# Hybrid layer: four token mixers, residual path and gated feed-forward network

A Trainium2 kernel in Tile, and a series of changes to it. Each change is traced through the code, then its result is given.

The kernel normalises the input, projects it in nine groups, runs four mixers (`dsa`, `pool`, `fox`, `ssd`), mixes their outputs, and ends with a gated feed-forward network and a down projection. Each fp32 weight tile of `queue`, and each activation it multiplies, is split into a high and a low F32R part, and `tile_matmuls` (in the down projection, `down`) sums three products of them in PSUM. `load` brings weights in on the sync queue, ScalarE makes the high parts, VectorE the low parts, and GpSimd helps with SBUF elementwise work. Statistics, mixers and the later `new_h`, `ffn_stats` and `residual` work are Python generators that `step` advances between matmul groups and `drain` runs to their end. Tagged pools with fixed `bufs` counts hand out slots, and the scheduler derives the semaphores from the accesses to each tile in program order.

## The inputs

The reference program's inputs, by name, type and shape:

~~~text
x: float32 [1, 256, 2048]
meta_tokens: float32 [16, 2048]
norm_mix_pre: float32 [1, 2048]
norm_mix_post: float32 [1, 2048]
norm_ffn_pre: float32 [1, 2048]
norm_ffn_post: float32 [1, 2048]
w_in: float32 [1, 2048, 4564]
ssd_conv_w: float32 [1, 4, 1024]
ssd_conv_b: float32 [1, 1024]
ssd_dt_bias: float32 [1, 8]
ssd_a_log: float32 [1, 8]
ssd_d: float32 [1, 8]
ssd_norm: float32 [1, 512]
pool_w: float32 [1, 4, 128, 128]
pool_scale: float32 [1, 512]
fox_f_bias: float32 [1, 8]
dsa_kv_norm: float32 [1, 128]
dsa_w_uk: float32 [1, 8, 128, 64]
dsa_w_uv: float32 [1, 8, 128, 64]
w_out: float32 [1, 2048, 2048]
ffn_w_gate: float32 [1, 2048, 5632]
ffn_w_up: float32 [1, 2048, 5632]
ffn_conv_w: float32 [1, 3, 5632]
ffn_conv_b: float32 [1, 5632]
ffn_w_down: float32 [1, 5632, 2048]
~~~

## The kernel

This version passes the check below. Parts that the changes do not touch are left out, as marked.

~~~python
from contextlib import ExitStack
import concourse.bass as bass
from concourse import mybir
from concourse._compat import with_exitstack
F32 = mybir.dt.float32
F32R = mybir.dt.float32r
AF = mybir.ActivationFunctionType
ALU = mybir.AluOpType
AX = mybir.AxisListType
P = 128
NMETA = 16
SEQ = 256
L = NMETA + SEQ
LQ = SEQ + 2
D = 2048
KT = D // P
FFN = 5632
FT = FFN // P
H = 8
HD = 64
EPS = 1e-6
TOPK = 64
STEPS = 2
PRE = 6
WARM = (11, 0, 0)
PIECES = (4, 2, 2, 2)
LATER = 1
BIG = 1e30
NOT_ADMISSIBLE = -3.0e38
TAKEN = -3.39e38
TAKEN_LIMIT = -3.2e38
SEG = ((0, 16), (16, 128), (144, 128))
SEGQ = ((0, 2), (2, 128), (130, 128))
C_GPRE, C_GPOST, C_GFFN = 0, 16, 32
C_CONVW, C_CONVB = 48, 80
C_SSDN, C_POOLS, C_KVN, C_DSKIP = 88, 92, 96, 97
C_FCW, C_FCB = 101, 101 + 3 * FT
C_MASK15 = C_FCB + FT
C_PARITY, C_MASK01, C_OWN = C_MASK15 + 1, C_MASK15 + 3, C_MASK15 + 5
NCOL = C_OWN + 8
C_SELFOX, C_SELSSD, C_SELTOK = 2 * P, 3 * P, 4 * P
NCST = 5 * P
W_IN_GROUPS = {
# ... lines 44 to 53 left out
G_IDX, G_DQ, G_XS, G_BC, G_FK, G_FQ, G_FV, G_Z, G_POOL = W_IN_GROUPS
ORDER = ("idx", "dq", "fk", "fq", "xs", "fv", "bc", "z", "pool")
NG = len(ORDER)
NARROW = (G_DQ, G_FQ, G_Z)
MIX_ROWS = {"dsa": 12, "fox": 8, "ssd": 0, "pool": 4}
MIX_ORDER = ("dsa", "pool", "fox", "ssd")
def bcast(ap, dims):
    return bass.AP(tensor=ap.tensor, offset=ap.offset, ap=[ap.ap[0], *dims])
@with_exitstack
def hybrid_layer(ctx: ExitStack, tc, t):
# ... lines 64 to 66 left out
    V = nc.vector
    G = nc.gpsimd
    const = ctx.enter_context(tc.tile_pool(name="const", bufs=1))
    wpool = ctx.enter_context(tc.tile_pool(name="wpool", bufs=1))
    dram = ctx.enter_context(tc.tile_pool(name="dram", bufs=1, space=bass.MemoryType.DRAM))
    pacc = ctx.enter_context(tc.tile_pool(name="pacc", bufs=4, space=bass.MemoryType.PSUM))
    pmix = ctx.enter_context(tc.tile_pool(name="pmix", bufs=4, space=bass.MemoryType.PSUM))
    pin = tc.keep_in_program_order
    def acc():
        return pacc.tile([P, 512], F32, tag="acc", name="acc")
    def mix_ps():
        return pmix.tile([P, 512], F32, tag="mx", name="mx")
    cols = const.tile([P, NCOL], F32, name="cols")
    rows = const.tile([P, 32], F32, name="rows")
    cst = const.tile([P, NCST], F32, name="cst")
    ident, upper = cst[:, 0:P], cst[:, P:2 * P]
    sel_fox, sel_ssd, sel_tok = (cst[0:16, c:c + P] for c in (C_SELFOX, C_SELSSD, C_SELTOK))
    ones = const.tile([P, P], F32, name="ones")
    V.memset(ones, 1.0)
    def col(c):
        return cols[:, c:c + 1]
    queue = []
# ... lines 89 to 92 left out
    NJ = FT // 4
    for j in range(NJ):
        queue += [t["w_gate"][4 * j + c] for c in range(4)]
        queue += [t["w_up"][4 * j + c] for c in range(4)]
# ... lines 97 to 99 left out
    def load(i):
        if i >= len(queue) or i in raws:
            return
        raws[i] = wpool.tile([P, 2048], F32, tag="raw", bufs=3, name="raw")
        n = PIECES[i] if i < 4 else 1
        for q in range(n):
            c = slice(2048 * q // n, 2048 * (q + 1) // n)
            if i < 3:
                k = slice(4 * q // n, 4 * (q + 1) // n)
                nc.sync.dma_start(xr[i][:, k, :], t["xT"][:, 4 * i + k.start:4 * i + k.stop, :])
            nc.sync.dma_start(raws[i][:, c], queue[i][:, c])
    def split_hi(i, half, n, pool=None):
        load(i)
        hi = (pool or wpool).tile([P, 1024], F32R, tag="whi", bufs=4, name="whi")
        lo = (pool or wpool).tile([P, 1024], F32R, tag="wlo", bufs=4, name="wlo")
        halves[i, half] = (hi, lo)
        steps = []
        for q in range(n):
            c = slice(1024 * q // n, 1024 * (q + 1) // n)
            src = raws[i][:, 1024 * half + c.start:1024 * half + c.stop]
            act(hi[:, c], src, AF.Copy)
            steps.append((lo[:, c], src, hi[:, c].bitcast(F32)))
        return iter(steps)
    def split_lo(steps, most=None):
        for _, (lo, src, hi) in zip(range(most or 16), steps):
            V.tensor_tensor(lo, src, hi, ALU.subtract)
    def split(i, half, pool=None):
        if i < len(queue):
            split_lo(split_hi(i, half, 2 if i == 0 else 1, pool))
    done = set()
    gens = []
    finished = set()
    def step(most=1):
        ran = 0
        for g in list(gens):
            if g[2] is not None and g[2] not in done:
                continue
            try:
                g[2] = next(g[1])
            except StopIteration:
                gens.remove(g)
                finished.add(g[0])
            ran += 1
            if ran == most:
                break
        return ran
    def drain(name):
        while name not in finished:
            assert step(), name
    state = {"next": 0}
    def tile_matmuls(accs, hi_lo, kts, n, feat, first, last, sub=None):
        i = state["next"]
        state["next"] += 1
        for half in range(2):
            if (i, half) not in halves:
                split(i, half)
        load(i + 1)
        load(i + 2)
        def pair(f, half, kk):
            hi, lo = halves[i, half]
            k = 2 * half + kk
            xh, xl = hi_lo(kts[k])
            c = slice(kk * 512 + f * P, kk * 512 + (f + 1) * P)
            st = first and k == 0
            en = last and k == 3
            mm(accs[f][:, :n], hi[:, c], xh, start=st, stop=False)
            mm(accs[f][:, :n], hi[:, c], xl, start=False, stop=False)
            mm(accs[f][:, :n], lo[:, c], xh, start=False, stop=en)
        for part in range(2):
            if (i + 1, part) not in halves:
                split(i + 1, part)
            if last:
                for f in (2 * part, 2 * part + 1):
                    for k in range(4):
                        pair(f, k // 2, k % 2)
            else:
                for kk in range(2):
                    for f in range(4):
                        pair(f, part, kk)
            step(STEPS)
        for half in range(2):
            del halves[i, half]
    def rstd_columns(small, sq, scale, segs, ps, meanwhile=None):
        n_seg, ng = len(segs), len(sq)
        order = [(g, j, i) for g in range(ng) for j in range(len(sq[g])) for i in (1, 2, 0)]
        for g, j, i in order:
            c0, n = segs[i]
            mm(ps[0:n, g * n_seg + i:g * n_seg + i + 1], sq[g][j][:, c0:c0 + n], ones[:, 0:1],
               start=(g, j, i) == order[0], stop=(j == len(sq[g]) - 1), skip_group_check=True)
        w = ng * n_seg
        v = small.tile([P, 4, 8], F32, tag="rs", bufs=2, name="rs")
        G.memset(v, 1.0)
        n0 = segs[0][1]
        pv = ps[:, 0:w].rearrange("p (g s) -> p g s", g=ng)
        vv = v[:, 0, 0:w].rearrange("p (g s) -> p g s", g=ng)
        V.tensor_scalar(vv[0:n0, :, 0:1], pv[0:n0, :, 0:1], scale, EPS, op0=ALU.mult, op1=ALU.add)
        V.tensor_scalar(vv[:, :, 1:n_seg], pv[:, :, 1:n_seg], scale, EPS, op0=ALU.mult, op1=ALU.add)
        rsqrt(v[:, 0, 0:w], v[:, 1, 0:w], v[:, 2, 0:w], v[:, 3, 0:w], meanwhile)
        return v[:, 2, 0:w]
    def rsqrt(v, s, y, z, meanwhile=None):
        pin(act(s, v, AF.Sqrt))
        if meanwhile:
            meanwhile()
        V.reciprocal(y, s)
        V.tensor_tensor(z, y, y, ALU.mult)
        V.scalar_tensor_tensor(z, z, -0.5, v, op0=ALU.mult, op1=ALU.mult)
        V.scalar_tensor_tensor(y, z, 1.5, y, op0=ALU.add, op1=ALU.mult)
    def rstd_spread(y, i, n, out):
        nc.tensor.transpose(out, y[0:n, i:i + 1].to_broadcast([n, P]), ident[0:n, 0:n])
    def rstd_rows(small, sq, scale, segs, out_rows):
        y = rstd_columns(small, sq, scale, segs, mix_ps())
        yield
        for g in range(len(sq)):
            ps2 = mix_ps()
            for i, (c0, n) in enumerate(segs):
                rstd_spread(y, g * len(segs) + i, n, ps2[:, c0:c0 + n])
            tot = segs[-1][0] + segs[-1][1]
            act(out_rows[g], ps2[:, 0:tot], AF.Copy)
    def run(gen):
        for _ in gen:
            pass
    mixers = ExitStack()
    M = mixers.enter_context(tc.tile_pool(name="mixers", bufs=1, side="left"))
    xst = ExitStack()
    X = xst.enter_context(tc.tile_pool(name="xsplit", bufs=1, side="right"))
    def q4(dt=F32, w=L, name="q4"):
        full = M.tile([P, 4, L], dt, tag="q4", bufs=10, name=name)
        if w == L:
            return full
        f = bcast(full, [[1, 4 * w]])
        return f.rearrange("p (a b) -> p a b", b=w)
    xh = X.tile([P, KT, L], F32R, name="xh")
    xl = X.tile([P, KT, L], F32R, name="xl")
    xr = [q4(name="xr") for _ in range(4)]
    nc.sync.dma_start(cols[:, 0:KT], t["cols"][:, 0:KT])
    root = const.tile([P, 1], F32, name="root")
    def root_table():
        pin(act(root, ones[:, 0:1], AF.Sqrt))
    root_table()
    def keep_warm(n):
        ps = mix_ps()
        for _ in range(n):
            mm(ps[:, 0:P], ones, ones, start=True, stop=True)
    keep_warm(WARM[0])
    for c in range(3):
        load(c)
    nc.sync.dma_start(xr[3], t["xT"][:, 12:16, :])
    nc.sync.dma_start(cst, t["consts"])
    G.dma_start(rows, bass.AP(tensor=t["rows"].tensor, offset=t["rows"].offset, ap=[[0, P], [1, 32]]))
    for c in range(4):
        for k in range(4 * c, 4 * c + 4):
            if c == 0 and k % 2 == 0:
                split(0, k // 2)
            act(xh[:, k, :], xr[c][:, k % 4, :], AF.Copy, scale=col(C_GPRE + k))
            V.scalar_tensor_tensor(xl[:, k, :], xr[c][:, k % 4, :], col(C_GPRE + k), xh[:, k, :].bitcast(F32),
                                   op0=ALU.mult, op1=ALU.subtract)
    rstd = M.tile([P, L], F32, tag="rstd", name="rstd")
    sqs = M.tile([P, 4, L], F32, tag="q4", bufs=10, name="sqs")
    def stats():
        for c in range(4):
            sq = q4(name="xsq")
            if c < 3:
                G.tensor_tensor(sq, xr[c], xr[c], ALU.mult)
            else:
                act(sq, xr[c], AF.Square)
            E = G if c < 3 else V
# ... lines 266 to 275 left out
    U = {}
    def project(g):
# ... lines 278 to 280 left out
        for c in range(4):
            tile_matmuls(accs, lambda k: (xh[:, k, o:L], xl[:, k, o:L]), list(range(4 * c, 4 * c + 4)), n,
                         True, c == 0, c == 3)
            if state["next"] == 4:
                nc.sync.dma_start(cols[:, KT:], t["cols"][:, KT:])
            if state["next"] == 7:
                load_small()
        drain("stats")
        if g == G_IDX:
            c_raw = M.tile([P, L], F32, tag="s272", bufs=6, name="c_raw")
            qi = M.tile([P, 2, L], F32, tag="qi", name="qi")
            ki = M.tile([P, L], F32, tag="s272", bufs=6, name="ki")
            misc = M.tile([HD, L], F32, tag="s272", bufs=6, name="misc")
            V.tensor_tensor(c_raw, accs[0][:, :L], rstd, ALU.mult)
            V.tensor_tensor(qi[:, 0, :], accs[1][:, :L], rstd, ALU.mult)
            V.tensor_tensor(qi[:, 1, :], accs[2][:, :L], rstd, ALU.mult)
            V.tensor_tensor(ki[0:HD], accs[3][0:HD, :L], rstd[0:HD], ALU.mult)
            V.tensor_tensor(ki[HD:P], accs[3][0:HD, :L], rstd[0:HD], ALU.mult)
            V.tensor_tensor(misc, accs[3][HD:P, :L], rstd[HD:P], ALU.mult)
            U[g] = (c_raw, qi, ki, misc)
        else:
            u = q4(w=n, name=f"u{g}")
            for f in range(4):
                V.tensor_tensor(u[:, f, :], accs[f][:, :n], rstd[:, o:L], ALU.mult)
            U[g] = u
        done.add(g)
    mixed = {}
    def mixed_out(name):
        mixed[name] = (q4(F32R, LQ, name="mh" + name), q4(F32R, LQ, name="ml" + name))
        return mixed[name]
    tok = {}
    drow = dram.tile([16, 400], F32, name="drow")
    def small_values():
        c_raw, qi, ki, misc = U[G_IDX]
        raw = M.tile([P, 3, 20], F32, tag="raw20", name="raw20")
        V.memset(raw, 0.0)
        ps = mix_ps()
        pv = ps[:, 0:192].rearrange("p (s c) -> p s c", c=64)
        for i, (c0, n) in enumerate(SEG):
            nc.tensor.transpose(pv[0:n, i, :], misc[:, c0:c0 + n], ident[0:HD, 0:HD])
        V.tensor_copy(raw[0:16, 0, :], pv[0:16, 0, 0:20])
        V.tensor_copy(raw[:, 1:3, :], pv[:, 1:3, 0:20])
        yield
        w = M.tile([P, 8, 3, 16], F32, tag="sp", name="sp")
# ... lines 325 to 346 left out
        wi = M.tile([P, 3, 4], F32, tag="wi", name="wi")
# ... lines 348 to 361 left out
        cum = M.tile([P, 56], F32, tag="cum", name="cum")
# ... lines 363 to 371 left out
        rsb = M.tile([16, 400], F32, tag="rsb", name="rsb")
# ... lines 373 to 382 left out
        b0 = M.tile([P, 19], F32, tag="fb0", name="fb0")
# ... lines 384 to 389 left out
        a0 = M.tile([P, 2, 9], F32, tag="a0", name="a0")
# ... lines 391 to 393 left out
        e0 = M.tile([P, LQ], F32, tag="e0", name="e0")
# ... lines 395 to 398 left out
    def drow_ap(row, colm, dims):
        return bass.AP(tensor=drow.tensor, offset=drow.offset + row * 400 + colm, ap=dims)
    own = bcast(cols[:, C_OWN:C_OWN + 8], [[1, 8], [0, HD]])
    def heads(ap):
        return ap.rearrange("p (h d) -> p h d", d=HD)
    def repeat(src, n, name):
        dst = M.tile([P, n, P], F32, tag="relu", name="rep" + name)
        for f in range(n):
            G.tensor_copy(dst[:, f, :].rearrange("p (h t) -> p h t", t=16), bcast(src(f), [[0, H], [1, 16]]))
        return dst
    def block_diagonal(name):
        return M.tile([P, 512], F32, tag="blk", bufs=2, name="blk" + name)
    def attention(name, q, k, v, blk, bias):
        mh, ml = mixed_out(name)
        for qt, nk in ((1, 144), (2, 272)):
            qc = SEGQ[qt][0]
            s, bias_of = bias(qt)
            nb = 2 if qt == 1 else 1
            for h0 in range(0, H, 2 * nb):
                for e in range(2):
                    ps = mix_ps()
                    r = slice(HD * e, HD * e + HD)
                    for j in range(nb):
                        mm(ps[:, j * nk:(j + 1) * nk], q[r, h0 // 2 + j, qc:qc + P], k[r, h0 // 2 + j, 0:nk],
                           start=True, stop=True)
                    V.scalar_tensor_tensor(s[:, h0 + e:h0 + 2 * nb:2, :],
                                           ps[:, 0:nb * nk].rearrange("p (a b) -> p a b", b=nk), 0.125,
                                           bias_of(h0 + e, nb), op0=ALU.mult, op1=ALU.add)
                yield
            st = M.tile([P, 3, 8], F32, tag="st", bufs=2, name="st")
# ... lines 429 to 434 left out
            sm = M.tile([P, P], F32, tag="p0", bufs=2, name="sm")
            V.tensor_copy(sm.rearrange("p (h k) -> p h k", k=16), s[:, :, 0:16])
            ps = mix_ps()
            nc.tensor.transpose(ps[:, 0:P], sm, ident)
            p0 = M.tile([P, P], F32, tag="p0", bufs=2, name="p0")
            act(p0, ps[:, 0:P], AF.Copy)
            pts = []
            for kt in range(1, qt + 1):
                pt = M.tile([P, H, P], F32, tag="pt", bufs=2, name="pt")
# ... lines 444 to 457 left out
            o = M.tile([P, H, HD], F32, tag="o", bufs=2, name="o")
# ... lines 459 to 467 left out
        qb = M.tile([P, 4, 32], F32, tag="p0", bufs=2, name="qb")
# ... lines 469 to 474 left out
        s0 = M.tile([P, 24], F32, tag="s0", bufs=2, name="s0")
# ... lines 476 to 488 left out
        p0 = M.tile([P, P], F32, tag="p0", bufs=2, name="p0m")
# ... lines 490 to 497 left out
        act(mh[:, :, 0:2], pv, AF.Copy)
        V.tensor_tensor(ml[:, :, 0:2], pv, mh[:, :, 0:2].bitcast(F32), ALU.subtract)
        done.add("mix_" + name)
    wuk = M.tile([P, 512], F32, tag="o", bufs=2, name="wuk")
    wuv = M.tile([P, 512], F32, tag="o", bufs=2, name="wuv")
    def dsa():
        c_raw, qi, ki, misc = U[G_IDX]
        sq = M.tile([P, L], F32, tag="s272", bufs=6, name="csq")
        act(sq, c_raw, AF.Square)
        cr = M.tile([P, L], F32, tag="s272", bufs=6, name="crstd")
        yield from rstd_rows(M, [[sq]], 1.0 / P, SEG, [cr])
        c = M.tile([P, L], F32, tag="s272", bufs=6, name="c")
        V.scalar_tensor_tensor(c, c_raw, col(C_KVN), cr, op0=ALU.mult, op1=ALU.mult)
        yield
        sel = {}
        for qt, nk in ((1, 144), (2, 272)):
            q0 = SEG[qt][0]
            nb = 2 if qt == 1 else 1
            sc = M.tile([P, nk], F32, tag=f"sel{qt}", name=f"sel{qt}")
            r = M.tile([P, 4, nk], F32, tag="relu", name="relu")
            for h0 in range(0, 4, 2 * nb):
                for e in range(2):
                    ps = mix_ps()
                    rr = slice(HD * e, HD * e + HD)
                    for j in range(nb):
                        mm(ps[:, j * nk:(j + 1) * nk], qi[rr, h0 // 2 + j, q0:q0 + P], ki[rr, 0:nk], start=True, stop=True)
                    act(r[:, h0 + e:h0 + 2 * nb:2, :], ps[:, 0:nb * nk].rearrange("p (a b) -> p a b", b=nk), AF.Relu)
            yield
            wi = tok["wi"]
            V.tensor_scalar(sc, r[:, 0, :], wi[:, qt, 0:1], 0.0, op0=ALU.mult, op1=ALU.add)
            for h in range(1, 4):
                V.scalar_tensor_tensor(sc, r[:, h, :], wi[:, qt, h:h + 1], sc, op0=ALU.mult, op1=ALU.add)
            V.memset(sc[0:HD, nk - HD:nk], NOT_ADMISSIBLE)
            yield
            m8 = M.tile([P, 8], F32, tag="m8", name="m8")
# ... lines 533 to 540 left out
        vp = M.tile([P, 3, 512], F32, tag="v", bufs=2, name="vp")
        for pr in range(4):
            ps = mix_ps()
            mm(ps[:, 0:L], wuk[:, pr * P:(pr + 1) * P], c, start=True, stop=True)
            act(kp[:, pr, :], ps[:, 0:L], AF.Copy)
# ... lines 546 to 559 left out
        def bias(qt):
            if qt == 0:
                return None
            nk = 144 if qt == 1 else 272
            s = M.tile([P, H, nk], F32, tag=f"b{qt}", name=f"p{qt}")
            return s, lambda h0, nb: bcast(sel[qt], [[0, nb], [1, nk]])
        yield from attention("dsa", U[G_DQ], kp, vp, blk, bias)
    def conv_silu(u, first, name):
        out = q4(name=name)
        for f in range(4):
            w = C_CONVW + 4 * (first + f)
            V.tensor_scalar(out[:, f, :], u[:, f, :], col(w + 3), col(C_CONVB + first + f), op0=ALU.mult, op1=ALU.add)
            for s in (1, 2, 3):
                V.scalar_tensor_tensor(out[:, f, s:L], u[:, f, 0:L - s], col(w + 3 - s), out[:, f, s:L],
                                       op0=ALU.mult, op1=ALU.add)
            act(out[:, f, :], out[:, f, :], AF.Silu)
            yield
        U[name] = out
    def ssd():
        yield from conv_silu(U[G_XS], 0, "xs")
        xs = U["xs"]
        xdt = M.tile([P, 3, 512], F32, tag="v", bufs=2, name="xdt")
# ... lines 582 to 594 left out
        e1 = M.tile([P, H, SEQ], F32, tag="b2", name="e1")
        G.dma_start(e1, drow_ap(0, NMETA, [[0, P], [400, H], [1, SEQ]]))
        e2 = M.tile([P, H, P], F32, tag="b1", name="e2")
# ... lines 598 to 610 left out
        g0 = M.tile([P, LQ], F32, tag="g0", name="g0")
        gm = M.tile([P, 2, SEQ + P], F32, tag="relu", name="gm")
        brep = M.tile([P, 2, 64], F32, tag="p0", bufs=2, name="brep")
# ... lines 614 to 637 left out
        for qt in (0, 1, 2):
            c0, n = SEGQ[qt]
            py = mix_ps()
            for h in range(H if qt else 0):
                hs = slice(HD * h, HD * h + HD)
                mm(py[:, hs], e1[:, h, (qt - 1) * P:qt * P], xdt[:, 1, hs], start=(h == 0), stop=False,
                   skip_group_check=True)
# ... lines 645 to 647 left out
            y = M.tile([P, 512], F32, tag="o", bufs=2, name="y")
            act(y[0:n, :], py[0:n, :], AF.Copy)
            yield
            ps = mix_ps()
            for f in range(4):
                nc.tensor.transpose(ps[:, f * P:f * P + n], y[0:n, f * P:(f + 1) * P], ident[0:n, 0:n])
            for f in range(4):
                V.scalar_tensor_tensor(yt[:, f, c0:c0 + n], xs[:, f, L - LQ + c0:L - LQ + c0 + n], col(C_DSKIP + f),
                                       ps[:, f * P:f * P + n], op0=ALU.mult, op1=ALU.add)
            yield
        yield G_Z
        z = U[G_Z]
        sq = q4(w=LQ, name="gsq")
        for f in range(4):
            act(z[:, f, :], z[:, f, :], AF.Silu)
            V.tensor_tensor(yt[:, f, :], yt[:, f, :], z[:, f, :], ALU.mult)
            act(sq[:, f, :], yt[:, f, :], AF.Square)
            if f % 2:
                yield
        rb = [M.tile([P, LQ], F32, tag="rb", bufs=2, name="rb") for _ in range(2)]
        yield from rstd_rows(M, [[sq[:, 0, :], sq[:, 1, :]], [sq[:, 2, :], sq[:, 3, :]]], 1.0 / 256, SEGQ, rb)
        yield
        mh, ml = mixed_out("ssd")
        for f in range(4):
            V.scalar_tensor_tensor(yt[:, f, :], yt[:, f, :], col(C_SSDN + f), rb[f // 2], op0=ALU.mult, op1=ALU.mult)
            act(mh[:, f, :], yt[:, f, :], AF.Copy)
            V.tensor_tensor(ml[:, f, :], yt[:, f, :], mh[:, f, :].bitcast(F32), ALU.subtract)
            if f % 2:
                yield
        done.add("mix_ssd")
    def fox():
        bt = {}
        cum = tok["cum"]
        b1 = M.tile([P, H, 144], F32, tag="b1", name="fb1")
        G.dma_start(b1, drow_ap(8, 0, [[0, P], [400, H], [1, 144]]))
        b2 = M.tile([P, H, L], F32, tag="b2", name="fb2")
        G.dma_start(b2, drow_ap(8, 0, [[0, P], [400, H], [1, L]]))
        b0 = tok["b0"]
        yield
        for h in range(H):
            pin(V.tensor_scalar(b1[:, h, :], b1[:, h, :], -1.0, cum[:, 24 + h:25 + h], op0=ALU.mult, op1=ALU.add))
        G.affine_select(b1[:, :, 16:144], b1[:, :, 16:144], pattern=[[0, H], [-1, P]], compare_op=ALU.is_ge, fill=-BIG,
                        base=0, channel_multiplier=1)
        yield
        for h in range(H):
            pin(V.tensor_scalar(b2[:, h, :], b2[:, h, :], -1.0, cum[:, 40 + h:41 + h], op0=ALU.mult, op1=ALU.add))
        G.affine_select(b2[:, :, 144:L], b2[:, :, 144:L], pattern=[[0, H], [-1, P]], compare_op=ALU.is_ge, fill=-BIG,
                        base=0, channel_multiplier=1)
        yield G_FV
        vt = U[G_FV]
        v = M.tile([P, 3, 512], F32, tag="v", bufs=2, name="fv")
        vrep = repeat(lambda f: vt[:, f, 0:16], 4, "fox")
        blk = block_diagonal("fox")
        for i, (c0, n) in enumerate(SEG):
            ps = mix_ps()
            for f in range(4):
                nc.tensor.transpose(ps[:, f * P:(f + 1) * P], vt[:, f, c0:c0 + n] if i else vrep[:, f, :], ident)
            act(v[0:n, i, :], ps[0:n, :], AF.Copy)
            if i == 0:
                V.tensor_tensor(heads(blk), heads(ps), own, ALU.mult)
            yield
        def bias(qt):
            if qt == 0:
                return b0[:, 0:16]
            b = b1 if qt == 1 else b2
            return b, lambda h0, nb: b[:, h0:h0 + 2 * nb - 1:2, :]
        yield from attention("fox", U[G_FQ], U[G_FK], v, blk, bias)
    pw = M.tile([P, 4, P], F32, tag="pw", name="pw")
    def pool():
# ... lines 717 to 720 left out
        for g, win in enumerate((2, 4, 8, 16)):
            a = M.tile([P, 2, L], F32, tag="relu", name="ws")
# ... lines 723 to 744 left out
    def load_small():
        nc.sync.dma_start(wuk, t["w_uk"])
        nc.sync.dma_start(wuv, t["w_uv"])
        nc.sync.dma_start(pw, t["pool_w"])
# ... lines 749 to 761 left out
    T = tst.enter_context(tc.tile_pool(name="resid", bufs=1, side="right"))
    xT = T.tile([P, KT, LQ], F32, name="xT2")
    G.dma_start(xT, t["xT"][:, :, L - LQ:L])
    mo = T.tile([P, KT, LQ], F32, name="mo")
    ssum = T.tile([P, LQ], F32, name="ssum")
    def square_add(total, src, first):
        if first:
            act(total, src, AF.Square)
        else:
            sq = T.tile([P, LQ], F32, tag="tsq", bufs=2, name="tsq")
            act(sq, src, AF.Square)
            V.tensor_tensor(total, total, sq, ALU.add)
    for f4 in range(4):
        accs = [acc() for _ in range(4)]
        if f4 == 3:
            root_table()
        for m, name in enumerate(MIX_ORDER):
            drain(name)
            mh, ml = mixed[name]
            tile_matmuls(accs, lambda k: (mh[:, k, :], ml[:, k, :]), [0, 1, 2, 3], LQ, True, m == 0, m == 3)
        for f in range(4):
            k = 4 * f4 + f
            if k < KT - 1:
                square_add(ssum, accs[f][:, :LQ], k == 0)
            else:
                slast = T.tile([P, LQ], F32, tag="tsq", bufs=2, name="slast")
                act(slast, accs[f][:, :LQ], AF.Square)
            V.tensor_scalar(mo[:, k, :], accs[f][:, :LQ], col(C_GPOST + k), None, op0=ALU.mult)
    strict = ctx.enter_context(ExitStack())
    strict.enter_context(tc.manual_schedule(engines={mybir.EngineType.DVE, mybir.EngineType.Activation}))
    mrstd = mix_ps()
    pieces = split_hi(state["next"] + 1, 0, 4)
    split_lo(pieces, 1)
    y = rstd_columns(T, [[ssum, slast]], 1.0 / D, SEGQ, mix_ps(), lambda: split_lo(pieces, 1))
    split_lo(pieces)
    keep_warm(WARM[1])
    for i, (c0, n) in enumerate(SEGQ):
        rstd_spread(y, i, n, mrstd[:, c0:c0 + n])
    keep_warm(WARM[2])
    mixers.close()
    F = ctx.enter_context(tc.tile_pool(name="ffn", bufs=1, side="left"))
    xtok = F.tile([P, 2, D], F32, name="xtok")
    yT = F.tile([P, FT, SEQ], F32, name="yT")
    rstd2 = F.tile([P, LQ], F32, name="rstd2")
    hst = ExitStack()
    HP = hst.enter_context(tc.tile_pool(name="ffn_in", bufs=1, side="left"))
    hh = HP.tile([P, KT, LQ], F32R, name="hh")
    hl = HP.tile([P, KT, LQ], F32R, name="hl")
    def new_x(k):
        V.tensor_tensor(mo[:, k, :], mo[:, k, :], mrstd[:, :LQ], ALU.mult)
        (V if k < 2 else G).tensor_tensor(xT[:, k, :], xT[:, k, :], mo[:, k, :], ALU.add)
    def new_h(k):
        act(hh[:, k, :], xT[:, k, :], AF.Copy, scale=col(C_GFFN + k))
        V.scalar_tensor_tensor(hl[:, k, :], xT[:, k, :], col(C_GFFN + k), hh[:, k, :].bitcast(F32),
                               op0=ALU.mult, op1=ALU.subtract)
    new_x(0)
    new_x(1)
    for k in range(PRE):
        new_h(k)
        new_x(k + 2)
    def new_hs():
        for k in range(PRE, KT, 2):
            for kk in (k, k + 1):
                new_h(kk)
                if kk + 2 < KT:
                    new_x(kk + 2)
            yield
    gens.append(["new_h", new_hs(), None])
    def ffn_stats(gate):
        for k in range(KT):
            if k == 0:
                pin(act(ssum, xT[:, k, :], AF.Square))
            else:
                sq = T.tile([P, LQ], F32, tag="tsq", bufs=2, name="tsq")
                pin(act(sq, xT[:, k, :], AF.Square))
                pin((G if k % 2 else V).tensor_tensor(ssum, ssum, sq, ALU.add))
            if k % 4 == 3:
                yield
        y = rstd_columns(T, [[ssum]], 1.0 / D, SEGQ, gate[3][:, 264:272])
        yield
        for i, (c0, n) in enumerate(SEGQ):
            rstd_spread(y, i, n, gate[i][:, 264:264 + n])
            act(rstd2[:, c0:c0 + n], gate[i][:, 264:264 + n], AF.Copy)
    def residual():
        for i in range(2):
            c0 = SEGQ[i + 1][0]
            for k0 in range(0, KT, 4):
                ps = acc()
                for j in range(4):
                    nc.tensor.transpose(ps[:, j * P:(j + 1) * P], xT[:, k0 + j, c0:c0 + P], ident)
                act(xtok[:, i, k0 * P:(k0 + 4) * P], ps, AF.Copy)
                yield
    feats = lambda k: (hh[:, k, :], hl[:, k, :])
    feats2 = lambda k: (hh[:, k, 2:LQ], hl[:, k, 2:LQ])
    def finish(j, gate, up):
        for f in range(4):
            k = 4 * j + f
            gs = tmp.tile([P, LQ], F32, tag="gs", bufs=2, name="gs")
            cv = tmp.tile([P, SEQ], F32, tag="cv", bufs=2, name="cv")
            V.tensor_tensor(gs, gate[f][:, :LQ], rstd2, ALU.mult)
            w = C_FCW + 3 * k
            act(cv, gs[:, 2:LQ], AF.Identity, bias=col(C_FCB + k), scale=col(w + 2))
            V.scalar_tensor_tensor(cv, gs[:, 1:LQ - 1], col(w + 1), cv, op0=ALU.mult, op1=ALU.add)
            V.scalar_tensor_tensor(cv, gs[:, 0:SEQ], col(w), cv, op0=ALU.mult, op1=ALU.add)
            act(cv, cv, AF.Silu)
            us = tmp.tile([P, SEQ], F32, tag="us", bufs=2, name="us")
            V.tensor_tensor(us, up[f][:, :SEQ], rstd2[:, 2:LQ], ALU.mult)
            V.tensor_tensor(yT[:, k, :], us, cv, ALU.mult)
    tmp = F
    for j in range(NJ):
        gate = [acc() for _ in range(4)]
        for c in range(4):
            tile_matmuls(gate, feats, list(range(4 * c, 4 * c + 4)), LQ, True, c == 0, c == 3)
        if j == 0:
            drain("new_h")
            strict.close()
            gens.append(["ffn_stats", ffn_stats(gate), None])
        up = [mix_ps() for _ in range(4)]
        for c in range(4):
            tile_matmuls(up, feats2, list(range(4 * c, 4 * c + 4)), SEQ, True, c == 0, c == 3)
        if j == 0:
            drain("ffn_stats")
            gens.append(["residual", residual(), None])
        finish(j, gate, up)
    drain("residual")
    hst.close()
    tst.close()
    E = ctx.enter_context(tc.tile_pool(name="down", bufs=1, side="right"))
    gpost_row = E.tile([P, D], F32, name="gpost_row")
    G.dma_start(gpost_row, bass.AP(tensor=t["rows"].tensor, offset=t["rows"].offset + 32, ap=[[0, P], [1, D]]))
    po = [[acc() for _ in range(4)], [mix_ps() for _ in range(4)]]
    LAST = 4
    def ysplit(k):
        yh = E.tile([P, SEQ], F32R, tag="yh", bufs=LAST + 1, name="yh")
        yl = E.tile([P, SEQ], F32R, tag="yl", bufs=LAST + 1, name="yl")
        act(yh, yT[:, k, :], AF.Copy)
        V.tensor_tensor(yl, yT[:, k, :], yh.bitcast(F32), ALU.subtract)
        return yh, yl
    def down(k, i, y):
        for half in range(2):
            hi, lo = halves[base + k, half]
            for q in range(2):
                o = po[i][2 * half + q]
                c = slice(512 * q, 512 * q + 512)
                yh, yl = (a[:, i * P:(i + 1) * P] for a in y)
                mm(o, yh, hi[:, c], start=(k == 0), stop=False)
                mm(o, yl, hi[:, c], start=False, stop=False)
                mm(o, yh, lo[:, c], start=False, stop=(k == FT - 1))
    base = state["next"]
    ys = {0: ysplit(0)}
    for k in range(FT):
        i = base + k
        for half in range(2):
            if (i, half) not in halves:
                split(i, half)
        load(i + 1)
        load(i + 2)
        if k + 1 < FT:
            ys[k + 1] = ysplit(k + 1)
            for half in range(2):
                split(i + 1, half, E if FT - LAST <= k + 1 < FT - 2 else None)
        if k < FT - LAST:
            for b in range(2):
                down(k, b, ys[k])
    for b in range(2):
        for k in range(FT - LAST, FT):
            down(k, b, ys[k])
    for b in range(2):
        st = E.tile([P, 8], F32, tag="fst", bufs=2, name="fst")
        V.memset(st, 0.0)
        yo = E.tile([P, D], F32, tag="yo", bufs=2, name="yo")
        for q in range(4):
            junk = E.tile([P, 512], F32, tag="junk", bufs=2, name="junk")
# ... lines 935 to 949 left out
    def cols_of(v, n):
        return v.reshape(n, P).T
# ... lines 952 to 967 left out
    def tiles(w):
        k, n = w.shape
        return w.reshape(k // 512, 4, P, n // 512, 512).transpose(3, 0, 2, 1, 4).reshape(-1, P, 2048)
# ... lines 971 to 985 left out
def kernel(**inputs):
    import concourse.bacc as _bacc
    import concourse.tile as _tile
    from concourse.bass_utils import run_bass_kernel_spmd as _run
    arrays = layout(inputs)
    nc = _bacc.Bacc("TRN2", target_bir_lowering=False, num_devices=1)
    t = {n: nc.dram_tensor(n, a.shape, F32, kind="ExternalInput").ap() for n, a in arrays.items()}
    t["out"] = nc.dram_tensor("out_0_dram", (SEQ, D), F32, kind="ExternalOutput").ap()
    with _tile.TileContext(nc) as tc:
        hybrid_layer(tc, t)
    r = _run(nc, [arrays], core_ids=[0])
    return r.results[0]["out_0_dram"].reshape(1, SEQ, D)
~~~

## The check

Each version is built for the chip and then run in the instruction-level simulator with its race detector on. The run must end, and the outputs must be finite and agree with the reference within bounds. A version can fail by a data race (a PSUM bank conflict among them), a semaphore race, a deadlock, NaN or inf, wrong values, a read of memory that it has not written, or a refusal by the build. The simulator fills memory that was never written with NaN and refuses most reads of bytes that still belong to an earlier tile. Tile gives a tile its slot at its first write; tiles of one tag take their slots in the order in which the code first writes them, while other ready work may be reordered; a deadlock over slots is found when the kernel is built.

## Change 1, to the kernel above

This one passes the check and is taken as given; a later change starts from it.

~~~diff
--- before.py
+++ after.py
@@ -138,12 +138,13 @@
                 g[2] = next(g[1])
             except StopIteration:
                 gens.remove(g)
-                finished.add(g[0])
+                finished.add(g[0]); print('fin',g[0],state['next'],ORDER[min(8,(state['next']-1)//4)])
             ran += 1
             if ran == most:
                 break
         return ran
     def drain(name):
+        if name not in finished: print('drain',name,state['next'])
         while name not in finished:
             assert step(), name
     state = {"next": 0}
~~~

## Change 2, on top of change 1

~~~diff
--- before.py
+++ after.py
@@ -21,8 +21,7 @@
 EPS = 1e-6
 TOPK = 64
 STEPS = 2
-PRE = 6
-WARM = (11, 0, 0)
+NWARM = 11
 PIECES = (4, 2, 2, 2)
 LATER = 1
 BIG = 1e30
@@ -108,24 +107,21 @@
                 k = slice(4 * q // n, 4 * (q + 1) // n)
                 nc.sync.dma_start(xr[i][:, k, :], t["xT"][:, 4 * i + k.start:4 * i + k.stop, :])
             nc.sync.dma_start(raws[i][:, c], queue[i][:, c])
-    def split_hi(i, half, n, pool=None):
+    def split_parts(i, half, n, pool=None):
         load(i)
         hi = (pool or wpool).tile([P, 1024], F32R, tag="whi", bufs=4, name="whi")
         lo = (pool or wpool).tile([P, 1024], F32R, tag="wlo", bufs=4, name="wlo")
         halves[i, half] = (hi, lo)
-        steps = []
         for q in range(n):
             c = slice(1024 * q // n, 1024 * (q + 1) // n)
             src = raws[i][:, 1024 * half + c.start:1024 * half + c.stop]
             act(hi[:, c], src, AF.Copy)
-            steps.append((lo[:, c], src, hi[:, c].bitcast(F32)))
-        return iter(steps)
-    def split_lo(steps, most=None):
-        for _, (lo, src, hi) in zip(range(most or 16), steps):
-            V.tensor_tensor(lo, src, hi, ALU.subtract)
+            V.tensor_tensor(lo[:, c], src, hi[:, c].bitcast(F32), ALU.subtract)
+            yield
     def split(i, half, pool=None):
         if i < len(queue):
-            split_lo(split_hi(i, half, 2 if i == 0 else 1, pool))
+            for _ in split_parts(i, half, 2 if i == 0 else 1, pool):
+                pass
     done = set()
     gens = []
     finished = set()
@@ -180,7 +176,7 @@
             step(STEPS)
         for half in range(2):
             del halves[i, half]
-    def rstd_columns(small, sq, scale, segs, ps, meanwhile=None):
+    def rstd_columns(small, sq, scale, segs, ps):
         n_seg, ng = len(segs), len(sq)
         order = [(g, j, i) for g in range(ng) for j in range(len(sq[g])) for i in (1, 2, 0)]
         for g, j, i in order:
@@ -195,12 +191,10 @@
         vv = v[:, 0, 0:w].rearrange("p (g s) -> p g s", g=ng)
         V.tensor_scalar(vv[0:n0, :, 0:1], pv[0:n0, :, 0:1], scale, EPS, op0=ALU.mult, op1=ALU.add)
         V.tensor_scalar(vv[:, :, 1:n_seg], pv[:, :, 1:n_seg], scale, EPS, op0=ALU.mult, op1=ALU.add)
-        rsqrt(v[:, 0, 0:w], v[:, 1, 0:w], v[:, 2, 0:w], v[:, 3, 0:w], meanwhile)
+        rsqrt(v[:, 0, 0:w], v[:, 1, 0:w], v[:, 2, 0:w], v[:, 3, 0:w])
         return v[:, 2, 0:w]
-    def rsqrt(v, s, y, z, meanwhile=None):
+    def rsqrt(v, s, y, z):
         pin(act(s, v, AF.Sqrt))
-        if meanwhile:
-            meanwhile()
         V.reciprocal(y, s)
         V.tensor_tensor(z, y, y, ALU.mult)
         V.scalar_tensor_tensor(z, z, -0.5, v, op0=ALU.mult, op1=ALU.mult)
@@ -237,11 +231,9 @@
     def root_table():
         pin(act(root, ones[:, 0:1], AF.Sqrt))
     root_table()
-    def keep_warm(n):
-        ps = mix_ps()
-        for _ in range(n):
-            mm(ps[:, 0:P], ones, ones, start=True, stop=True)
-    keep_warm(WARM[0])
+    warm = mix_ps()
+    for _ in range(NWARM):
+        mm(warm[:, 0:P], ones, ones, start=True, stop=True)
     for c in range(3):
         load(c)
     nc.sync.dma_start(xr[3], t["xT"][:, 12:16, :])
@@ -791,14 +783,9 @@
     strict = ctx.enter_context(ExitStack())
     strict.enter_context(tc.manual_schedule(engines={mybir.EngineType.DVE, mybir.EngineType.Activation}))
     mrstd = mix_ps()
-    pieces = split_hi(state["next"] + 1, 0, 4)
-    split_lo(pieces, 1)
-    y = rstd_columns(T, [[ssum, slast]], 1.0 / D, SEGQ, mix_ps(), lambda: split_lo(pieces, 1))
-    split_lo(pieces)
-    keep_warm(WARM[1])
+    y = rstd_columns(T, [[ssum, slast]], 1.0 / D, SEGQ, mix_ps())
     for i, (c0, n) in enumerate(SEGQ):
         rstd_spread(y, i, n, mrstd[:, c0:c0 + n])
-    keep_warm(WARM[2])
     mixers.close()
     F = ctx.enter_context(tc.tile_pool(name="ffn", bufs=1, side="left"))
     xtok = F.tile([P, 2, D], F32, name="xtok")
@@ -815,27 +802,35 @@
         act(hh[:, k, :], xT[:, k, :], AF.Copy, scale=col(C_GFFN + k))
         V.scalar_tensor_tensor(hl[:, k, :], xT[:, k, :], col(C_GFFN + k), hh[:, k, :].bitcast(F32),
                                op0=ALU.mult, op1=ALU.subtract)
+    pieces = split_parts(state["next"] + 1, 0, 2)
     new_x(0)
     new_x(1)
-    for k in range(PRE):
-        new_h(k)
-        new_x(k + 2)
+    new_h(0)
+    new_x(2)
+    new_h(1)
+    new_x(3)
+    next(pieces)
+    new_x(4)
+    new_h(2)
+    new_x(5)
+    new_h(3)
+    next(pieces)
     def new_hs():
-        for k in range(PRE, KT, 2):
+        for k in range(4, KT, 2):
             for kk in (k, k + 1):
-                new_h(kk)
                 if kk + 2 < KT:
                     new_x(kk + 2)
+                new_h(kk)
             yield
     gens.append(["new_h", new_hs(), None])
     def ffn_stats(gate):
         for k in range(KT):
             if k == 0:
-                pin(act(ssum, xT[:, k, :], AF.Square))
+                act(ssum, xT[:, k, :], AF.Square)
             else:
                 sq = T.tile([P, LQ], F32, tag="tsq", bufs=2, name="tsq")
-                pin(act(sq, xT[:, k, :], AF.Square))
-                pin((G if k % 2 else V).tensor_tensor(ssum, ssum, sq, ALU.add))
+                act(sq, xT[:, k, :], AF.Square)
+                (G if k % 2 else V).tensor_tensor(ssum, ssum, sq, ALU.add)
             if k % 4 == 3:
                 yield
         y = rstd_columns(T, [[ssum]], 1.0 / D, SEGQ, gate[3][:, 264:272])
~~~

The change makes weight splitting a generator, `split_parts`, drops the later warm-up calls and `meanwhile`, reorders `new_x` and `new_h`, and unpins `ffn_stats`. Two things are to be checked: whether every slice of `hh` and `hl` is written in program order before the `tile_matmuls` call that reads it, and whether the two `next(pieces)` calls fill all of the `hi` and `lo` tiles they register in `halves`.

`new_h(0)` to `new_h(3)` stand before the FFN loop, each after the `new_x` of its index, as do `new_x(4)` and `new_x(5)`. `new_hs` runs k = 4, 6, ..., 14, with `new_x(kk + 2)` before `new_h(kk)` and two slices per yield. Each `tile_matmuls` call makes two `step(STEPS)` calls. The mixers and `stats` are drained, so two turns leave one for `new_h` even beside `small_values`. Thus c = 0 reads slices 0 to 3 and emits 4 to 7, c = 1 emits 8 to 11, and c = 2 emits 12 to 15. Each group precedes its reading call.

The body of `split_parts` starts at the first `next`: it registers `halves[i, half]` and writes columns 0:512 of `hi` and `lo`. The second `next` writes 512:1024 and halts at a yield with nothing left. The call at c = 0 finds that half present and splits only half 1, the fourth of four `whi` slots.

Without `pin`, `ffn_stats` still has its dependencies through `ssum` and `sq`, so every sum reads finished squares.

Verdict: it passes the check.

Result: the version passed the check.

## Change 3, to the kernel above

~~~diff
--- before.py
+++ after.py
@@ -302,6 +302,8 @@
             u = q4(w=n, name=f"u{g}")
             for f in range(4):
                 V.tensor_tensor(u[:, f, :], accs[f][:, :n], rstd[:, o:L], ALU.mult)
+                if g == G_Z:
+                    act(u[:, f, :], u[:, f, :], AF.Silu)
             U[g] = u
         done.add(g)
     mixed = {}
@@ -415,12 +417,13 @@
             s, bias_of = bias(qt)
             nb = 2 if qt == 1 else 1
             for h0 in range(0, H, 2 * nb):
-                for e in range(2):
-                    ps = mix_ps()
-                    r = slice(HD * e, HD * e + HD)
-                    for j in range(nb):
+                pair = [mix_ps() for _ in range(2)]
+                for j in range(nb):
+                    for e, ps in enumerate(pair):
+                        r = slice(HD * e, HD * e + HD)
                         mm(ps[:, j * nk:(j + 1) * nk], q[r, h0 // 2 + j, qc:qc + P], k[r, h0 // 2 + j, 0:nk],
                            start=True, stop=True)
+                for e, ps in enumerate(pair):
                     V.scalar_tensor_tensor(s[:, h0 + e:h0 + 2 * nb:2, :],
                                            ps[:, 0:nb * nk].rearrange("p (a b) -> p a b", b=nk), 0.125,
                                            bias_of(h0 + e, nb), op0=ALU.mult, op1=ALU.add)
~~~

The change applies `AF.Silu` to the `G_Z` projection inside `project` and makes `attention` issue score matmuls alternately into two `mix_ps` tiles. Two things are to be checked: whether both `mix_ps` tiles of a `pair` can hold slots together and be complete before they are read, and whether `z` passes through Silu exactly once before it multiplies `yt` in `ssd`.

`pmix` has `bufs=4`, and each `mx` tile is [P, 512] F32, one 2 KiB bank per partition. A `pair` takes two. With nb = 2 and nk = 144 a tile is filled in columns 0:288; with nb = 1 and nk = 272, in 0:272. Each matmul has `start=True, stop=True` on its own columns, and the Trainium skill's page "PSUM — Partial Sum Buffer" says such a start clears status bits, not data. Both `V.scalar_tensor_tensor` reads follow the whole `j` loop with no yield between, so the pairs hold.

In `project`, `act(u[:, f, :], u[:, f, :], AF.Silu)` runs for `G_Z` before `U[g] = u` and `done.add(g)`. `ssd` passes `yield G_Z` only afterwards, takes `z = U[G_Z]`, and its loop still has `act(z[:, f, :], z[:, f, :], AF.Silu)` ahead of the multiply.

The gate is Silu of Silu. A pre-activation of 2 becomes 1.762, then 1.503; -1 becomes -0.269, then -0.116. The factor differs per element, so the normalisation over 256 channels cannot divide it out, and `mixed["ssd"]` carries wrong values to the output.

Verdict: it gives wrong values.

Result: the version gave wrong values.

~~~text
output 0 (1, 256, 2048): relative error 1.030e-01 (under 2e-2 is asked for); farthest at (0, 161, 902): 13.438958168029785 for 10.081392288208008
~~~

## Change 4, on top of change 2

~~~diff
--- before.py
+++ after.py
@@ -863,6 +863,13 @@
             us = tmp.tile([P, SEQ], F32, tag="us", bufs=2, name="us")
             V.tensor_tensor(us, up[f][:, :SEQ], rstd2[:, 2:LQ], ALU.mult)
             V.tensor_tensor(yT[:, k, :], us, cv, ALU.mult)
+    LAST = 4
+    def ysplit(k):
+        yh = Y.tile([P, SEQ], F32R, tag="yh", bufs=LAST + 1, name="yh")
+        yl = Y.tile([P, SEQ], F32R, tag="yl", bufs=LAST + 1, name="yl")
+        act(yh, yT[:, k, :], AF.Copy)
+        V.tensor_tensor(yl, yT[:, k, :], yh.bitcast(F32), ALU.subtract)
+        return yh, yl
     tmp = F
     for j in range(NJ):
         gate = [acc() for _ in range(4)]
@@ -879,20 +886,16 @@
             drain("ffn_stats")
             gens.append(["residual", residual(), None])
         finish(j, gate, up)
-    drain("residual")
+        if j == NJ - 3:
+            drain("residual")
+            tst.close()
+            Y = ctx.enter_context(tc.tile_pool(name="down_in", bufs=1, side="right"))
+            gpost_row = Y.tile([P, D], F32, name="gpost_row")
+            G.dma_start(gpost_row, bass.AP(tensor=t["rows"].tensor, offset=t["rows"].offset + 32, ap=[[0, P], [1, D]]))
+            ys = {0: ysplit(0), 1: ysplit(1)}
     hst.close()
-    tst.close()
     E = ctx.enter_context(tc.tile_pool(name="down", bufs=1, side="right"))
-    gpost_row = E.tile([P, D], F32, name="gpost_row")
-    G.dma_start(gpost_row, bass.AP(tensor=t["rows"].tensor, offset=t["rows"].offset + 32, ap=[[0, P], [1, D]]))
     po = [[acc() for _ in range(4)], [mix_ps() for _ in range(4)]]
-    LAST = 4
-    def ysplit(k):
-        yh = E.tile([P, SEQ], F32R, tag="yh", bufs=LAST + 1, name="yh")
-        yl = E.tile([P, SEQ], F32R, tag="yl", bufs=LAST + 1, name="yl")
-        act(yh, yT[:, k, :], AF.Copy)
-        V.tensor_tensor(yl, yT[:, k, :], yh.bitcast(F32), ALU.subtract)
-        return yh, yl
     def down(k, i, y):
         for half in range(2):
             hi, lo = halves[base + k, half]
@@ -904,7 +907,6 @@
                 mm(o, yl, hi[:, c], start=False, stop=False)
                 mm(o, yh, lo[:, c], start=False, stop=(k == FT - 1))
     base = state["next"]
-    ys = {0: ysplit(0)}
     for k in range(FT):
         i = base + k
         for half in range(2):
~~~

The change closes `tst` after iteration `NJ - 3` of the FFN loop, opens pool `Y` there, and moves `gpost_row` and the first `ysplit` call into it, with an added `ysplit(1)` beside it. Two things are to be checked: whether every access to a tile of `T` is issued before `tst.close()`, and whether the `yh` and `yl` tiles, including `ys[1]` as the down loop assigns it, fit the `LAST + 1` slots.

`NJ` = 44 // 4 = 11, so the close follows j = 8. `T` holds `xT`, `mo`, `ssum` and the `tsq` and `rs` tiles. In the FFN phase `new_h` and `ffn_stats` use them, both drained at j = 0, and `residual` reads `xT`. `drain("residual")` loops until that generator has finished and stands directly before `tst.close()`. Iterations 9 and 10 read `hh` and `hl` from `HP`, and the tiles of `finish` lie in `F`. `Y` needs 8 KiB for `gpost_row` and 10 KiB for five `yh` and five `yl` slots, where `xT` and `mo` alone had 33,024 bytes.

`finish(0)` wrote `yT` slices 0 to 3, so both early `ysplit` calls read written data. At k = 0 the loop assigns `ys[1]` afresh. The early copy's only accessors are its own `act` and subtract, so its release waits for no matmul.

`ysplit(4)` takes the slot of the unread copy, `ysplit(5)` that of `ysplit(0)`, and `ysplit(k)` from 6 on that of `ysplit(k - 5)`. `ysplit(43)` needs tile 38, whose `down` calls are issued at k = 38, four iterations earlier.

Verdict: it passes the check.

Result: the version passed the check.

## Change 5, to the kernel above

~~~diff
--- before.py
+++ after.py
@@ -516,11 +516,12 @@
             sc = M.tile([P, nk], F32, tag=f"sel{qt}", name=f"sel{qt}")
             r = M.tile([P, 4, nk], F32, tag="relu", name="relu")
             for h0 in range(0, 4, 2 * nb):
-                for e in range(2):
-                    ps = mix_ps()
-                    rr = slice(HD * e, HD * e + HD)
-                    for j in range(nb):
+                pair = [mix_ps() for _ in range(2)]
+                for j in range(nb):
+                    for e, ps in enumerate(pair):
+                        rr = slice(HD * e, HD * e + HD)
                         mm(ps[:, j * nk:(j + 1) * nk], qi[rr, h0 // 2 + j, q0:q0 + P], ki[rr, 0:nk], start=True, stop=True)
+                for e, ps in enumerate(pair):
                     act(r[:, h0 + e:h0 + 2 * nb:2, :], ps[:, 0:nb * nk].rearrange("p (a b) -> p a b", b=nk), AF.Relu)
             yield
             wi = tok["wi"]
@@ -659,7 +660,6 @@
         z = U[G_Z]
         sq = q4(w=LQ, name="gsq")
         for f in range(4):
-            act(z[:, f, :], z[:, f, :], AF.Silu)
             V.tensor_tensor(yt[:, f, :], yt[:, f, :], z[:, f, :], ALU.mult)
             act(sq[:, f, :], yt[:, f, :], AF.Square)
             if f % 2:
~~~

The change makes `dsa` issue its indexer matmuls alternately into two `mix_ps` tiles and removes the `AF.Silu` activation of `z` from `ssd`. Two things are to be checked: whether the `z` that multiplies `yt` in `ssd` has had Silu applied to it exactly once, and whether both tiles of each `pair` obtain slots and are fully written before the `AF.Relu` activations read them.

In `project`, the group `G_Z` takes the `else` branch: `V.tensor_tensor(u[:, f, :], accs[f][:, :n], rstd[:, o:L], ALU.mult)` and then `U[g] = u`. That is the scaled linear projection. After `yield G_Z`, `ssd` sets `z = U[G_Z]`, and the loop's first statement is now `V.tensor_tensor(yt[:, f, :], yt[:, f, :], z[:, f, :], ALU.mult)`. Silu is applied zero times on this path. A value of 2 multiplies by 2 where the gate is 1.762; -1 multiplies by -1 where it is -0.269; -4 by -4 where it is -0.072. The missing factor is the sigmoid of each element, so the later normalisation over 256 channels cannot remove it.

The indexer `pair` takes two of the four `pmix` slots, one bank each. For nb = 2 and nk = 144 there is one trip filling columns 0:288; for nb = 1 and nk = 272, two trips filling 0:272. Each matmul starts and stops its own column range, and both `AF.Relu` activations follow the whole `j` loop without a yield, so that place holds.

The wrongly gated `yt` goes through `mixed_out("ssd")` into the mixing matmuls, and the layer's output is finite but wrong.

Verdict: it gives wrong values.

Result: the version gave wrong values.

~~~text
output 0 (1, 256, 2048): relative error 3.452e-01 (under 2e-2 is asked for); farthest at (0, 30, 732): 3.8140110969543457 for -6.769956588745117
~~~
